# A change to a kernel

A Trainium2 kernel in raw Bass. Each change is traced through the code before it is run; then its result is given, and at the end why.

## The inputs

From the reference program:

~~~python
D_MODEL = 1024
BATCH = 1
SEQ = 256
DEPTH = 1
PLE_DIM = 256
D_CONF = D_MODEL // 2
D_SC = D_MODEL // 2
N_GROUPS_CONF = 8
N_GROUPS_SC = 8
CONF_KERNEL = 31
SC_KERNEL = 3
FFN_KERNEL = 3
D_FF = 2816
EPS = 1e-6
W_IN_COLS = 2 * D_CONF + 3 * D_SC + 2 * D_MODEL
HEAD_DIM = 64
SWA_Q_HEADS = 8
SWA_KV_HEADS = 2
SWA_GROUP = SWA_Q_HEADS // SWA_KV_HEADS
WINDOW = 128
DIFF_HEADS = 4
DIFF_V_DIM = 2 * HEAD_DIM
SWA_WIDTH = SWA_Q_HEADS * HEAD_DIM
DIFF_WIDTH = DIFF_HEADS * DIFF_V_DIM
MIX_WIDTH = SWA_WIDTH + DIFF_WIDTH
QA_COLS = SWA_Q_HEADS * HEAD_DIM
KA_COLS = SWA_KV_HEADS * HEAD_DIM
VA_COLS = SWA_KV_HEADS * HEAD_DIM
QB_COLS = DIFF_HEADS * 2 * HEAD_DIM
KB_COLS = DIFF_HEADS * 2 * HEAD_DIM
VB_COLS = DIFF_HEADS * DIFF_V_DIM
IN_COLS = QA_COLS + KA_COLS + VA_COLS + QB_COLS + KB_COLS + VB_COLS
Q_BLOCK = 128
D_FF_2 = 4 * D_MODEL
CONV_WIDTH = 3
_drawn_inputs = setup_inputs
def setup_inputs(seed=0):
    out = dict(first_inputs(seed))
    for name, value in second_inputs(seed + 1).items():
        if name != "x":
            out[name + "_2"] = value
    return out
def setup_inputs(seed=0):
    import zlib
    import numpy as np
    out = dict(_drawn_inputs(seed))
    spreads = {}
    factors = {'b_gate': 8.0,
     'ln_a_b': 4.768,
     'conv_f_b': 4.076,
     'g_ple': 5.335,
     'diff_lq1_2': 6.161,
     'diff_lk1_2': 5.218,
     'conv_b_2': 3.421,
     'diff_lq2_2': 64.0,
     'diff_lk2_2': 64.0}
    for name, (base, spread) in spreads.items():
        noise = np.random.default_rng([zlib.crc32(name.encode()), seed]).standard_normal(out[name].shape)
        drawn = base * np.exp(spread * noise) if base else spread * noise
        out[name] = __import__('jax').numpy.asarray(drawn.astype(out[name].dtype))
    for name, factor in factors.items():
        out[name] = (out[name] * factor).astype(out[name].dtype)
    return out
~~~

## The kernel

This version passes the check below. Parts that the changes do not touch are left out, as marked.

~~~python
import math
from contextlib import ExitStack
import numpy as np
import concourse.bass as bass
from concourse import mybir
P = 128
TOK = 256
D = 1024
DC = D // P
D_CONF = D_SC = 512
CK = D_CONF // P
TAPS_A, TAPS_B, TAPS_F = 31, 3, 3
# ... lines 13 to 17 left out
HD = 64
EPS = 1e-6
SWA_HEADS, DIFF_HEADS = 8, 4
LAMBDA_INIT = 0.8 - 0.6 * math.exp(-0.3 * 0)
MASKED = 1e30
# ... lines 23 to 46 left out
TILE0["out2"] = TILE0["in2"] + 18 + 5 + 3
TILE0["up2"] = TILE0["out2"] + 8
TILE0["down2"] = TILE0["up2"] + 2 * FC2
# ... lines 50 to 55 stand in the diff
             ("k_b", 3), ("v_b", 2), ("q_b", 3), ("v_b", 3)]
# ... lines 57 to 80 stand in the diff
            steps[at + 3]["y_chunks"] = [2, 3]
# ... lines 82 to 88 stand in the diff
BEGUN_WITH = [step["out2"][1] for step in STEPS if step["out2"]]
IN2_TILE = {}
for _step in STEPS:
    _tiles = [IN2_TILES[_step["unit"]]] if _step["unit"] is not None else []
    _y_tiles = [("y", _c) for _c in _step["y_chunks"][:1] if _c < LATE_Y]
    _v_tiles = [("v_T", _step["v_trans"])] if _step["v_trans"] is not None else []
# ... lines 95 to 97 left out
assert TILE0["in2"] + len(IN2_TILE) == TILE0["out2"]
CHUNK0 = {}
_n = 0
for _name, _chunks in [("h_in", DC), ("s", CK), ("a", CK), ("mix", DC), ("f", FC), ("y", DC), ("f2", FC2)]:
    CHUNK0[_name] = _n
# ... lines 103 to 122 left out
SCALED0 = {"in": 0, "up": IN_DEFERRED, "gate": IN_DEFERRED + 2 * FC,
           "up2": IN_DEFERRED + 2 * FC + DC}
# ... lines 125 to 130 stand in the diff
assert sum(CONV_STEPS[:LN_MEAN]) >= 2 * TAPS_A
def on_pool(u):
# ... lines 133 to 160 left out
SWA_ORDER = [h for j in range(4) for h in (j, j + 4)]
MAPS = [("swa", h, 0) for h in SWA_ORDER] + [("diff", h, m) for h in range(4) for m in range(2)]
DEN = []
for _kind, _, _m in MAPS:
    DEN.append((DEN[-1] if DEN else 0) + (2 if _m else 1))
def tile_release():
    r = {}
    for i in range(CK):
# ... lines 169 to 173 left out
        r[TILE0["a_out"] + i] = ("op_lo", CHUNK0["mix"] + 2 * i + 2)
    for n in range(2 * DC):
        r[20 + n] = ("gates_ready", n + 1)
    for c in range(DC):
# ... lines 178 to 180 left out
        r[TILE0["out2"] + c] = ("branch_ready", 4 + c + 1)
    for j in range(FC):
        r[TILE0["up"] + 2 * j] = ("taps_done", 2 * j + 2)
        r[TILE0["up"] + 2 * j + 1] = ("src_ready", CHUNK0["f"] + j + 1)
# ... lines 185 to 191 stand in the diff
def build(nc, d):
    f32, f32r = mybir.dt.float32, mybir.dt.float32r
    ALU, ACT, AX = mybir.AluOpType, mybir.ActivationFunctionType, mybir.AxisListType
    ds = bass.ds
    with ExitStack() as ctx:
        sem = lambda name: ctx.enter_context(nc.semaphore(name))
        at = [(nc.sbuf_base + 31) // 32 * 32]
# ... lines 199 to 201 left out
        def sb(name, shape, dt=f32, offset=None, past=0):
            size = 4 * math.prod(shape[1:])
            if offset is not None:
                return nc.alloc_sbuf_tensor_at(name, shape, dt, offset=offset)
            at[0] = aligned(at[0] - past, size) + past
            t = nc.alloc_sbuf_tensor_at(name, shape, dt, offset=at[0])
            at[0] += size
# ... lines 209 to 215 stand in the diff
        lexp = sb("lexp", [P, 2])
        neg_lam = sb("neg_lam", [P, 1])
# ... lines 218 to 243 left out
        src = [sb(f"src{i}", [P, TOK]) for i in range(2)]
# ... lines 245 to 247 left out
        at[0] = sq_at + 4 * TOK * SQ_RING
# ... lines 249 to 286 left out
        score = place("score", [P, N_SWA, 3 * PIECE])
        prob_T = [place(f"prob_T{i}", [P, 3 * P]) for i in range(2)]
        y_a, y_b = place("y_a", [P, 2, 512]), place("y_b", [P, 2, 512])
        y_hi, y_lo = place("y_hi", [P, DC, TOK], f32r), place("y_lo", [P, DC, TOK], f32r)
        neg_max = place("neg_max", [P, 16, 2])
        row_sum = place("row_sum", [P, 16, 2])
        rden = place("rden", [P, 16, 2])
        y_ss = place("y_ss", [P, 5, 2])
        y_ms, y_rstd = place("y_ms", [P, 5, 2]), place("y_rstd", [P, 5, 2])
        bank = [ctx.enter_context(nc.psum_tensor(f"bank{i}", [P, 512], f32)) for i in range(8)]
# ... lines 297 to 300 left out
        score_ps, probT_ps, pv_ps = [bank[6], bank[7]], bank[4], bank[5]
        def y_tile(c):
            if c >= LATE_Y:
                return late_y[(c - LATE_Y) % 2][:, 0:TOK]
            half = c % 2 if c < 4 else 0
# ... lines 306 to 311 stand in the diff
            return bank[UP2_BANKS[0]][:, TOK:] if name == "up2" else stat
        def rbc_of(name):
# ... lines 314 to 330 left out
        def block_cols(m):
            if m < N_SWA:
                return ((0, P + 1), (PIECE, 3 * PIECE - 2))
            return ((0, P), (P, 3 * P))
        def pieces(m):
            step = PIECE if m < N_SWA else P
            return score[:, m % N_SWA, 0:3 * step].rearrange("p (n k) -> p n k", n=3)[:, :, 0:P]
# ... lines 338 to 344 left out
        src_ready = sem("src_ready")
        first_in, first_hi, first_lo = sem("first_in"), sem("first_hi"), sem("first_lo")
        op_hi, op_lo = sem("op_hi"), sem("op_lo")
# ... lines 348 to 361 left out
        gg_ready = sem("gg_ready")
# ... lines 363 to 389 left out
        exp_done = sem("exp_done")
        pads_done = sem("pads_done")
        den_done = sem("den_done")
        trans_done = sem("trans_done")
        probT_done = sem("probT_done")
        pv_done = sem("pv_done")
        y_done = sem("y_done")
# ... lines 397 to 402 stand in the diff
        x_joined = sem("x_joined")
        half_done, o_ss_done = sem("half_done"), sem("o_ss_done")
# ... lines 405 to 409 left out
        def on_side(u):
            return u - UNIT0["out2"] in OUT2_SIDE
        def hi_of(u):
            return side_hi[u - UNIT0["out2"] - OUT2_SIDE[0]] if on_side(u) else w_hi[slot(u)]
# ... lines 414 to 421 left out
        def _(sp):
# ... lines 423 to 481 left out
        def _(pool):
# ... lines 483 to 507 left out
            def fill_pads():
                pool.wait_ge(unit_done, UNIT0["gate"])
                pool.wait_ge(const_in, 32)
                nc.gpsimd.memset(score[:, :, 2 * PIECE - 2:2 * PIECE], -MASKED).then_inc(pads_done, 1)
# ... lines 512 to 564 left out
            nc.gpsimd.tensor_tensor(rstd[:], mean_sq[:], minus_half[:, 0:4], ALU.pow
                                    ).then_inc(pow_step, 1)
# ... lines 567 to 578 stand in the diff
                    c = n - 3
                    if c == 0:
# ... lines 581 to 583 left out
                    nc.gpsimd.tensor_scalar(X[:, c, :], X[:, c, :], vcol("g_final", c), None,
                                            ALU.mult).then_inc(x_final, 1)
                    pool.wait_ge(x_final, 2 * c + 1)
                    nc.gpsimd.tensor_tensor(X[:, c, :], X[:, c, :], scales[:, 1, :], ALU.mult
# ... lines 588 to 618 left out
        def _(act):
            def round_unit(u, it=0, blocks=None):
# ... lines 621 to 623 left out
                if on_side(u):
                    act.wait_ge(unit_done, UNIT0["out2"])
                elif u >= RING:
                    act.wait_ge(unit_done, RING * it + (u - RING + 1))
                nc.scalar.activation(hi_of(u)[:, cols], raw[s][:, cols], ACT.Copy).then_inc(hi_ready, 1)
# ... lines 629 to 631 left out
            def square(name, c, source, scale=1.0):
# ... lines 633 to 648 left out
                nc.scalar.activation(to, source, ACT.Square, scale=scale).then_inc(sq_ready, 1)
            def gained(name, c, gain):
                nc.scalar.activation((h2_hi if name in ("in", "in2") else h_hi)[:, c, :],
                                     X[:, c, :], ACT.Copy, scale=gain).then_inc(h_hi_ready, 1)
# ... lines 653 to 656 left out
            def keep_scales(name, parts=1):
                act.wait_ge(rbc_ready, NORM[name] + 1)
                nc.scalar.activation(scales[:, 0:parts, :].rearrange("p s t -> p (s t)"),
                                     rbc_of(name)[:, 0:parts * TOK], ACT.Copy).then_inc(scales_ready, 1)
            def round_chunk(n, hi):
                act.wait_ge(src_ready, n + 1)
                nc.scalar.activation(hi, src[n % 2][:], ACT.Copy).then_inc(op_hi, 1)
# ... lines 664 to 712 left out
            def round_s(i):
                act.wait_ge(src_ready, CHUNK0["s"] + i + 1)
                nc.scalar.activation(s_hi[:, i, :], s_tile(i), ACT.Copy).then_inc(op_hi, 1)
# ... lines 716 to 731 left out
            for n in range(2 * DC):
# ... lines 733 to 742 left out
                nc.scalar.activation(g[:, c, :], in_tile(u), ACT.Sigmoid,
                                     bias=vcol("b_gate", b)).then_inc(gates_ready, 1)
# ... lines 745 to 771 left out
            for i in range(4):
                ahead(UNIT0["a_out"] + i)
                act.wait_ge(src_ready, CHUNK0["mix"] + 2 * i + 2)
                nc.scalar.activation(h2_hi[:, 2 * i:2 * i + 2, :].rearrange("p c t -> p (c t)"),
                                     bank[slot(TILE0["a_out"] + i)][:], ACT.Copy).then_inc(op_hi, 2)
            for c in range(DC):
# ... lines 778 to 784 stand in the diff
                nc.scalar.activation(ev[q][:], cg[q][:], ACT.Gelu_apprx_tanh).then_inc(gelu_ready, 1)
            def keep_x(b):
                act.wait_ge(xT_done, b + 1)
                for half in range(2):
                    nc.scalar.activation(X_tok[:, b, o_cols(half)], xT_ps[b][half][:], ACT.Copy
                                         ).then_inc(xT_kept, 1)
            def keep_branch_tok(b, half):
                act.wait_ge(branchT_done, b + 1)
                nc.scalar.activation(branch_tok[:, b, o_cols(half)], branch_ps[b][half][:], ACT.Copy,
                                     scale=post_rstd[:, b:b + 1]).then_inc(branchT_kept, 1)
            def feed_forward(name, it, value_conv, w, b, first=False, last_blocks=None, turn=0):
                base, n0 = UNIT0[name], FF_CHUNK0[name]
# ... lines 797 to 844 left out
            act.wait_ge(gg_ready, 1)
# ... lines 846 to 862 left out
            def copy_v(i):
                kind, h = V_TILES[i]
                act.wait_ge(vT_done, i + 1)
                to = v_a[:] if kind == "v_a" else v_b[:, :, P * h:P * (h + 1)]
                nc.scalar.activation(to, bank[slot(IN2_TILE["v_T", i])][:, 0:TOK].rearrange(
                    "p (b n) -> p b n", b=2), ACT.Copy).then_inc(v_ready, 1)
            def exps(m):
                act.wait_ge(negmax_done, 2 * (m + 1))
                for b, (lo, hi) in enumerate(block_cols(m)):
                    nc.scalar.activation(score[:, m % N_SWA, lo:hi], score[:, m % N_SWA, lo:hi],
                                         ACT.Exp, bias=neg_max[:, m, b:b + 1],
                                         accum_out=row_sum[:, m, b:b + 1]).then_inc(exp_done, 1)
            def copy_prob_T(m):
                act.wait_ge(trans_done, m + 1)
                if m >= 2:
                    act.wait_ge(pv_done, m - 1)
# ... lines 879 to 894 stand in the diff
                    keep_scales("final", 2)
                    act.wait_ge(lam_step, 2)
                    nc.scalar.activation(lexp[:], lsum[:], ACT.Exp).then_inc(lam_exp, 1)
                if step["v_trans"] is not None:
                    copy_v(step["v_trans"])
                if step["trans"] is not None:
# ... lines 901 to 910 stand in the diff
                    ahead(UNIT0["in2"] + n)
            def keep_branch(name, norm, c, unit, gain):
                act.wait_ge(unit_done, unit + 1)
                source = out2_tile(c)
                square(norm, c, source)
                nc.scalar.activation(branch[:, c, :], source, ACT.Copy, scale=vcol(gain, c)
                                     ).then_inc(branch_ready, 1)
            for c in range(DC):
                u = UNIT0["out2"] + c
# ... lines 920 to 955 left out
        def _(dve):
# ... lines 957 to 968 left out
            def gained_rest(name, c, gain):
                hi, lo = (h2_hi, h2_lo) if name in ("in", "in2") else (h_hi, h_lo)
# ... lines 971 to 974 left out
            def add_squares(name):
                for c in range(1, DC - 1):
# ... lines 977 to 980 left out
                    nc.vector.tensor_tensor(sumsq[:, 0, :], sq[(n - 1) % SQ_RING][:],
                                            sumsq[:, 0, :], ALU.add).then_inc(sum_ready, 1)
# ... lines 983 to 1004 left out
            def scale_tile(name, n, t, u, it=0, turn=0):
# ... lines 1006 to 1009 left out
                nc.vector.tensor_tensor(tile, tile, scales[:, 0, :], ALU.mult).then_inc(scaled, 1)
            def src_free(n):
                if n >= 2:
                    dve.wait_ge(op_lo, n - 1)
            def rest_of_chunk(n, hi, lo):
                dve.wait_ge(op_hi, n + 1)
                nc.vector.tensor_tensor(lo, src[n % 2][:], hi.bitcast(f32), ALU.subtract
                                        ).then_inc(op_lo, 1)
# ... lines 1018 to 1067 left out
            def in_sources(first):
                for c in (first, first + 1):
                    n = CHUNK0["h_in"] + c
                    src_free(n)
                    nc.vector.scalar_tensor_tensor(src[n % 2][:], X[:, c, :], g_first[:, c:c + 1],
                                                   rbc[:, 0:TOK], ALU.mult, ALU.mult
                                                   ).then_inc(src_ready, 1)
# ... lines 1075 to 1096 left out
            dve.wait_ge(src_ready, CHUNK0["h_in"] + DC)
# ... lines 1098 to 1106 left out
            def rest_s(i):
                dve.wait_ge(op_hi, CHUNK0["s"] + i + 1)
                nc.vector.tensor_tensor(s_lo[:, i, :], s_tile(i), s_hi[:, i, :].bitcast(f32),
                                        ALU.subtract).then_inc(op_lo, 1)
            for i in range(CK):
                for r in range(3):
                    u = 8 + 3 * i + r
                    ahead(u)
                    if r == 1:
                        dve.wait_ge(sig_ready, CK + i + 1)
                        dve.wait_ge(unit_done, u + 1)
                        nc.vector.tensor_tensor(cv_pad[:, i, TAPS_B - 1:], in_tile(u),
                                                ev[i][:], ALU.mult).then_inc(pad_ready, 1)
                    if r == 2:
                        dve.wait_ge(sconv_step, 3 * i + 3)
                        dve.wait_ge(unit_done, u + 1)
                        nc.vector.tensor_tensor(s_tile(i), s_tile(i), sconv[:, i % 2, :], ALU.mult
                                                ).then_inc(src_ready, 1)
# ... lines 1125 to 1127 left out
                    if r == 1:
# ... lines 1129 to 1133 left out
                        for tap in (0, 1):
                            dve.wait_ge(sconv_step, 3 * i + 1 + tap)
                            nc.vector.scalar_tensor_tensor(sc if tap == 0 else sconv[:, i % 2, :],
                                                           cv_pad[:, i, tap:tap + TOK],
                                                           vcol("conv_b_w", 3 * i + tap), sc,
                                                           ALU.mult, ALU.add).then_inc(sconv_step, 1)
# ... lines 1140 to 1152 left out
            for c in range(CK):
                nc.vector.tensor_tensor(conv[:, c, :], conv[:, c, :], rbc[:, 0:TOK],
                                        ALU.subtract).then_inc(ln_step, 1)
# ... lines 1156 to 1164 left out
            def affine(c):
                dve.wait_ge(ln_step, CK + c + 1)
                nc.vector.tensor_scalar(tmp[c][:], conv[:, c, :], vcol("ln_a_g", c),
                                        vcol("ln_a_b", c), ALU.mult, ALU.add).then_inc(affine_done, 1)
            def silu_chunk(c):
# ... lines 1170 to 1173 left out
                nc.vector.tensor_tensor(src[n % 2][:], tmp[c][:], ev[c][:], ALU.mult
                                        ).then_inc(src_ready, 1)
# ... lines 1176 to 1197 left out
            for i in range(4):
                ahead(UNIT0["ple"] + i)
# ... lines 1200 to 1205 stand in the diff
            dve.wait_ge(lam_step, 1)
            nc.vector.reduce_sum(lsum[:], lprod[:], axis=AX.X).then_inc(lam_step, 1)
            def pair_of(tile, i):
                return tile[:, 2 * i:2 * i + 2, :].rearrange("p c t -> p (c t)")
            def gated(i):
# ... lines 1211 to 1213 left out
                nc.vector.tensor_tensor(tile, tile, pair_of(gate_a, i), ALU.mult).then_inc(mix_step, 1)
            def mixed(i):
                dve.wait_ge(mix_step, 4 + i + 1)
                tile = bank[slot(TILE0["a_out"] + i)][:]
                nc.vector.tensor_tensor(tile, tile, pair_of(mix, i), ALU.add).then_inc(src_ready, 2)
            def rest_mixed(i):
                dve.wait_ge(op_hi, CHUNK0["mix"] + 2 * i + 2)
                nc.vector.tensor_tensor(pair_of(h2_lo, i), bank[slot(TILE0["a_out"] + i)][:],
                                        pair_of(h2_hi, i).bitcast(f32), ALU.subtract
                                        ).then_inc(op_lo, 2)
# ... lines 1224 to 1231 left out
            def add_to_x(name, c, source, wait):
# ... lines 1233 to 1244 left out
            def rest_of_hidden(n0, j, q):
                dve.wait_ge(op_hi, j + (n0 + 1))
                nc.vector.tensor_tensor(f_lo[:, ds(j, 1), :], src[q][:],
                                        f_hi[:, ds(j, 1), :].bitcast(f32), ALU.subtract
                                        ).then_inc(op_lo, 1)
            def tap(name, k, tile, c, source, col, w):
# ... lines 1251 to 1254 left out
                nc.vector.scalar_tensor_tensor(c[:, k:TOK], source[:, 0:TOK - k],
                                               vcol(w, 3 * col + (2 - k)), c[:, k:TOK],
                                               ALU.mult, ALU.add).then_inc(taps_done, 1)
            def value_tap(name, k, j, q, w, turn):
                tap(name, k, 2 * j + 1, cv[q], ff_tile(name, 2 * q + 1, turn), 2 * j + 1, w)
            def multiply(name, j, q, value_conv):
# ... lines 1261 to 1267 left out
                dve.wait_ge(op_lo, j + (FF_CHUNK0[name] - 1))
                nc.vector.tensor_tensor(src[q][:], value, ev[q][:], ALU.mult
                                        ).then_inc(src_ready, 1)
            def feed_forward(name, it, value_conv, w, first=False, last_blocks=None, turn=0):
                base, t0, n0 = UNIT0[name], TILE0[name], FF_CHUNK0[name]
# ... lines 1273 to 1338 left out
            def copy_out(tile, unit):
                kind, i = tile
                source = bank[slot(IN2_TILE[tile])]
                dve.wait_ge(unit_done, UNIT0["in2"] + unit + 1)
                dve.wait_ge(scales_ready, SCALES["final"])
                scale = HD ** -0.5 if kind[0] == "q" else 1.0
# ... lines 1345 to 1349 left out
                nc.vector.scalar_tensor_tensor(to, source[:, 0:TOK], scale, scales[:, 0, :],
                                               ALU.mult, ALU.mult).then_inc(copied, 1)
            def biased_max(m):
                kind, h, _ = MAPS[m]
# ... lines 1354 to 1358 left out
                if m >= N_SWA:
                    dve.wait_ge(trans_done, m - N_SWA + 1)
                nc.vector.scalar_tensor_tensor(
# ... lines 1362 to 1364 left out
                    ALU.mult, ALU.add).then_inc(bias_done, 1)
                dve.wait_ge(bias_done, m + 1)
                for b, (lo, hi) in enumerate(block_cols(m)):
                    nc.vector.tensor_reduce(neg_max[:, m, b:b + 1], score[:, m % N_SWA, lo:hi],
                                            axis=AX.X, op=ALU.max, negate=True).then_inc(negmax_done, 1)
            def denominators(m):
                kind, h, part = MAPS[m]
                dve.wait_ge(exp_done, 2 * (m + 1))
                nc.vector.reciprocal(rden[:, m, :], row_sum[:, m, :]).then_inc(den_done, 1)
                if part == 0:
                    return
                dve.wait_ge(den_done, DEN[m - 1] + 1)
                dve.wait_ge(lam_step, 3)
# ... lines 1378 to 1423 stand in the diff
                if n == 0:
                    mean_square("final")
                if n < 3:
                    ahead(UNIT0["in2"] + n)
                if n == 4:
                    dve.wait_ge(lam_exp, 1)
                    nc.vector.scalar_tensor_tensor(neg_lam[:], lexp[:, 1:2], LAMBDA_INIT,
                                                   lexp[:, 0:1], ALU.subtract, ALU.subtract
# ... lines 1432 to 1458 stand in the diff
                    ahead(UNIT0["in2"] + n - 1)
            def scale_branch(c):
                nc.vector.tensor_tensor(tmp[c % 4][:], branch[:, c, :], rbc[:, 0:TOK], ALU.mult
                                        ).then_inc(res_step, 1)
            for c in range(1 + len(OUT2_SIDE), DC):
                ahead(UNIT0["out2"] + c)
# ... lines 1465 to 1481 left out
            for n in range(1, DC // 2):
# ... lines 1483 to 1485 left out
                nc.vector.tensor_tensor(both, sq_pair[n - 1][:], both, ALU.add).then_inc(pair_sum, 1)
# ... lines 1487 to 1491 left out
            def with_gain(half, b):
                dve.wait_ge(o_ss_done, 2 * half + b + 1)
                nc.vector.tensor_tensor(o_gain[:, b, o_cols(half)], o_tile(half, b)[:],
                                        post_gain[:, o_cols(half)], ALU.mult).then_inc(o_gained, 1)
            def o_mean_square(b):
                dve.wait_ge(o_ss_done, 2 + b + 1)
                nc.vector.tensor_scalar(o_ms[:, b:b + 1], o_ss[:, b, 0:1], o_ss[:, b, 1:2], EPS,
                                        ALU.add, ALU.add).then_inc(o_ms_done, 1)
            def add_result(b, half):
                dve.wait_ge(o_gained, 2 * half + b + 1)
                nc.vector.scalar_tensor_tensor(X_tok[:, b, o_cols(half)], o_gain[:, b, o_cols(half)],
                                               o_rstd[:, b:b + 1], X_tok[:, b, o_cols(half)],
                                               ALU.mult, ALU.add).then_inc(out_ready, 1)
            def join_x(n):
# ... lines 1506 to 1508 left out
                nc.vector.tensor_tensor(X_tok[:, b, o_cols(half)], X_tok[:, b, o_cols(half)],
                                        branch_tok[:, b, o_cols(half)], ALU.add).then_inc(x_joined, 1)
# ... lines 1511 to 1538 left out
        sems = dict(pad_ready=pad_ready, sig_ready=sig_ready, src_ready=src_ready,
# ... lines 1540 to 1543 left out
        def _(pe):
# ... lines 1545 to 1658 left out
            for u in range(24):
# ... lines 1660 to 1669 left out
                hi, lo = (h2_hi, h2_lo) if early else (h_hi, h_lo)
# ... lines 1671 to 1783 left out
            def score_part(m, b):
                kind, h, part = MAPS[m]
# ... lines 1786 to 1794 left out
            def score_pair(m):
                kind, h, _ = MAPS[m]
                pe.wait_ge(copied, COPIED["q_a", h % 4] if kind == "swa" else COPIED["q_b", h])
                if m >= 2:
                    pe.wait_ge(bias_done, m)
                score_part(m, 0)
                score_part(m + 1, 1)
# ... lines 1802 to 1809 stand in the diff
                    last = nc.tensor.transpose(probT_ps[:, n * P:(n + 1) * P], source[:, n, :],
# ... lines 1811 to 1824 stand in the diff
                nc.tensor.matmul(pv_ps[:, width:2 * width], pt[:, P:2 * P], v[:, 0, cols],
                                 start=True, stop=False)
                nc.tensor.matmul(pv_ps[:, width:2 * width], pt[:, 2 * P:3 * P], v[:, 1, cols],
                                 start=False, stop=True).then_inc(pv_done, 1)
            def y_transposes(c):
                if ("y", c) in IN2_TILE:
                    bank_free(IN2_TILE["y", c])
                elif c < LATE_Y:
                    pass
# ... lines 1834 to 1840 stand in the diff
                    last = nc.tensor.transpose(y_tile(c)[:, b * P:(b + 1) * P], y, ident[:])
                last.then_inc(yT_done, 1)
            def out2_part(i, first, end):
                u, t = UNIT0["out2"] + i, TILE0["out2"] + i
# ... lines 1845 to 1853 stand in the diff
                                first == 0, end == DC, chunk_ready("y"), (hi_of(u), lo_of(u)))
                if end == DC:
                    last.then_inc(unit_done, 1)
            for n, step in enumerate(STEPS):
# ... lines 1858 to 1865 stand in the diff
                elif n > 1 and step["unit"] is not None:
                    project(step["unit"])
                if n != LATE_STEP:
                    for c in step["y_chunks"]:
                        y_transposes(c)
                if step["pv"] is not None:
                    value_product(step["pv"])
                if step["v_trans"] is not None:
                    transpose_v(step["v_trans"])
                if step["trans"] is not None:
                    transposes(step["trans"])
                if step["pair"] is not None:
                    score_pair(step["pair"])
# ... lines 1879 to 1887 stand in the diff
            for i in range(OUT2_BEGUN + 1, DC):
                out2_part(i, 0, DC)
# ... lines 1890 to 1945 left out
            for half in range(2):
# ... lines 1947 to 1949 left out
                for r in range(by_unit):
                    u, end = UNIT0["down2"] + 16 * half + r, r == FC2 // 2 - 1
                    unit_here(u)
                    if half == 0:
                        for k in (2 * r, 2 * r + 1):
                            pe.wait_ge(*chunk_ready("f2")(k))
# ... lines 1956 to 1981 left out
def kernel(**inputs):
# ... lines 1983 to 2017 left out
    swa = np.concatenate([diag, np.where(q < k, P + q - k, MASKED), diag], axis=1)
    diff = np.concatenate([diag, P + q - k, diag], axis=1)
# ... lines 2020 to 2038 left out
~~~

## The check

Each version is built for the chip and then run in the instruction-level simulator with its race detector on. The run must end, and the outputs must be finite and agree with the reference within bounds. A version can fail by a data race, a semaphore race, a deadlock, NaN or inf, wrong values, a read of memory that it has not written, or a refusal by the build. The simulator fills memory that was never written with NaN and refuses most reads of bytes that still belong to an earlier tile. The race detector takes semaphore waits and drains, with what follows from them, as order. Queue order serves between TensorE's matmuls and transposes, except in the row-tile case below; on another engine it does not order a compute instruction's write after an earlier compute instruction's read, whatever the distance. It also counts as data races, when nothing orders them, two engines on one PSUM bank and 32-partition quadrant, reads included; two matmuls from different row tiles of one tiling mode into one bank and quadrant; and two Pool instructions in which different Q7 cores both read or both write the same 16 partitions, the cores being counted from each operand's start partition. A wait on an engine's compute instruction covers its earlier compute instructions. Most reads of SBUF or PSUM bytes last written under another tensor's name are refused, padding included.

## Change 1, to the kernel above

~~~diff
--- before.py
+++ after.py
@@ -50,6 +50,8 @@
 UP2_BANKS = [(TILE0["up2"] + n) % RING for n in (0, 1)] + [4, 5] + \
     [(TILE0["up2"] + n) % RING for n in (2, 3)] + [6, 7]
 N_MAPS, N_SWA = 16, 8
+N_DIFF = (N_MAPS - N_SWA) // 2
+N_PROB = N_SWA + N_DIFF
 PIECE = P + 2
 IN2_TILES = [("k_a", 0), ("q_a", 0), ("v_a", 0), ("q_a", 1), ("q_a", 2), ("q_a", 3), ("k_b", 0),
              ("q_b", 0), ("k_b", 1), ("q_b", 1), ("v_b", 0), ("k_b", 2), ("v_b", 1), ("q_b", 2),
@@ -57,24 +59,29 @@
 COPIED = {tile: n + 1 for n, tile in enumerate(IN2_TILES)}
 V_TILES = [tile for tile in IN2_TILES if tile[0][0] == "v"]
 LATE_Y = 5
-LATE_STEP = 16
+LATE_STEP = None
 OUT2_BEGUN = 4
 OUT2_SIDE = (4, 5)
 def make_steps():
     steps = [dict(unit=u if u < len(IN2_TILES) else None, copies=[], v_trans=None, pair=None,
-                  score=None, trans=None, pv=None, y_sum=None, y_scale=None, y_chunks=[], out2=None)
-             for u in range(23)]
+                  score=None, den=None, trans=None, pv=None, y_sum=None, y_scale=None, y_chunks=[], out2=None)
+             for u in range(24)]
     for u, tile in enumerate(IN2_TILES):
         at = max(u, 2)
         steps[at]["copies"].append((tile, u))
         if tile in V_TILES:
             steps[at + (2 if tile[0] == "v_a" else 1)]["v_trans"] = V_TILES.index(tile)
     for m in range(N_MAPS):
-        steps[m + 3]["score"], steps[m + 4]["trans"], steps[m + 5]["pv"] = m, m, m
+        steps[m + 3]["score"], steps[m + 4]["den"] = m, m
+        if m < N_SWA:
+            steps[m + 4]["trans"], steps[m + 5]["pv"] = m, m
+        elif m % 2 == 1:
+            t = N_SWA + (m - N_SWA) // 2
+            steps[m + 5]["trans"], steps[m + 6]["pv"] = t, t
         if m % 2 == 0:
             steps[m + 3]["pair"] = m
     for i in range(5):
-        at = (7 if i == 0 else 7 + 2 * i) + 5
+        at = 12 if i == 0 else 13 + 2 * i
         steps[at]["y_sum"], steps[at + 1]["y_scale"] = i, i
         steps[at + 2]["y_chunks"] = [0, 1] if i == 0 else [3 + i]
         if i == 0:
@@ -82,7 +89,7 @@
     there = 0
     for n, step in enumerate(steps):
         if 0 <= n - len(IN2_TILES) < OUT2_BEGUN:
-            step["out2"] = (n - len(IN2_TILES), there)
+            step["out2"] = (n - len(IN2_TILES), there - len(steps[n - 1]["y_chunks"]))
         there += len(step["y_chunks"])
     return steps
 STEPS = make_steps()
@@ -125,6 +132,7 @@
 TAP0 = {"up": 0, "up2": FC}
 TAPS_DONE0 = {"up": 0, "up2": 2 * FC}
 GELU0 = {"up": 0, "up2": FC}
+SRC_BEFORE = {CHUNK0["f"]: CHUNK0["f"], CHUNK0["f2"]: CHUNK0["f2"] - DC}
 FF_CHUNK0 = {"up": CHUNK0["f"], "up2": CHUNK0["f2"]}
 CONV_STEPS = [0 if u < 8 else (2, 1, 2)[(u - 8) % 3] if u < 20 else 3 if u < LN_MEAN else 0
               for u in range(36)]
@@ -185,7 +193,7 @@
     for t in range(2 * FC2):
         r[TILE0["up2"] + t] = ("taps_done", TAPS_DONE0["up2"] + 2 * t + 2)
     for tile, t in IN2_TILE.items():
-        r[t] = ("src_ready", CHUNK0["y"] + tile[1] + (2 if tile[1] < 4 else 1)) if tile[0] == "y" else \
+        r[t] = ("op_lo", CHUNK0["y"] + tile[1] + (2 if tile[1] < 4 else 1)) if tile[0] == "y" else \
             ("v_ready", tile[1] + 1) if tile[0] == "v_T" else ("copied", COPIED[tile])
     return r
 RELEASE = tile_release()
@@ -209,7 +217,7 @@
             return t
         vec = sb("vec", [P, N_VEC])
         ident = sb("ident", [P, P])
-        gg = sb("gg", [P, DC])
+        gg, subln_gain = sb("gg", [P, DC]), sb("subln_gain", [P, 1])
         g_first = sb("g_first", [P, DC])
         ones_over = sb("ones_over", [P, P + 3])
         lsum = sb("lsum", [P, 2])
@@ -306,6 +314,8 @@
             return bank[IN2_TILE["y", c - half] % RING][:, half * TOK:(half + 1) * TOK]
         def vcol(name, i):
             return vec[:, ds(COL[name] + i, 1)]
+        def y_gain(c):
+            return vcol("swa_out_g_2", c) if c < 4 else subln_gain[:]
         xT_ps = [[bank[6], bank[7]], [bank[n] for n in UP2_BANKS[0:2]]]
         branch_ps = [[bank[n] for n in UP2_BANKS[4:6]], [bank[n] for n in UP2_BANKS[6:8]]]
         def stat_of(name):
@@ -397,6 +407,7 @@
         y_ss_done = sem("y_ss_done")
         y_ms_done, y_rstd_done, y_norm = sem("y_ms_done"), sem("y_rstd_done"), sem("y_norm")
         yT_done = sem("yT_done")
+        first_scaled, diff_joined = sem("first_scaled"), sem("diff_joined")
         post_gain_in = sem("post_gain_in")
         xT_done, xT_kept = sem("xT_done"), sem("xT_kept")
         branchT_done, branchT_kept = sem("branchT_done"), sem("branchT_kept")
@@ -567,12 +578,20 @@
             pool.wait_ge(pow_step, 1)
             nc.gpsimd.tensor_tensor(rstd_in2[:], rstd[:, 0:2], rstd[:, 2:4], ALU.mult
                                     ).then_inc(rstd_ready, 1)
+            def scale_first(m):
+                pool.wait_ge(den_done, DEN[m])
+                for b, (lo, hi) in enumerate(block_cols(m)):
+                    nc.gpsimd.tensor_scalar(score[:, m % N_SWA, lo:hi], score[:, m % N_SWA, lo:hi],
+                                            rden[:, m, b:b + 1], None, ALU.mult
+                                            ).then_inc(first_scaled, 1)
             for n, step in enumerate(STEPS):
                 if step["y_scale"] is not None:
                     i = step["y_scale"]
                     pool.wait_ge(y_ms_done, i + 1)
                     nc.gpsimd.tensor_tensor(y_rstd[:, i, :], y_ms[:, i, :], minus_half[:, 0:2],
                                             ALU.pow).then_inc(y_rstd_done, 1)
+                if step["den"] is not None and step["den"] >= N_SWA and step["den"] % 2 == 0:
+                    scale_first(step["den"])
                 if 0 < n <= len(IN2_TILES):
                     rest_of_unit(UNIT0["in2"] + n + LEAD)
                 if 3 <= n < 3 + DC:
@@ -778,7 +797,7 @@
                 ahead(UNIT0["o"] + c)
                 gained_and_squared("up", "up", c, vcol("g_ffn", c))
             def round_hidden(n0, j, q):
-                act.wait_ge(src_ready, j + (n0 + 1))
+                act.wait_ge(src_ready, j + (SRC_BEFORE[n0] + 1))
                 nc.scalar.activation(f_hi[:, ds(j, 1), :], src[q][:], ACT.Copy).then_inc(op_hi, 1)
             def gelu(name, j, q, per_pair):
                 act.wait_ge(taps_done, 2 * per_pair * j + (TAPS_DONE0[name] + 2))
@@ -879,16 +898,28 @@
                 nc.scalar.activation(prob_T[m % 2][:], probT_ps[:, 0:3 * P], ACT.Copy
                                      ).then_inc(probT_done, 1)
             def y_squares(i):
-                act.wait_ge(y_done, 2 * (8 if i == 0 else 8 + 2 * i))
+                if i == 0:
+                    act.wait_ge(y_done, 2 * N_SWA)
+                else:
+                    act.wait_ge(pv_done, N_SWA + i)
                 for b in range(2):
-                    part = y_a[:, b, :] if i == 0 else y_b[:, b, P * (i - 1):P * i]
+                    part = y_a[:, b, :] if i == 0 else pv_ps[:, b * P:(b + 1) * P]
                     if 2 * i + b:
                         act.wait_ge(y_ss_done, 2 * i + b)
                     nc.scalar.activation(y_sq[:, 0:part.shape[-1]], part, ACT.Square,
                                          accum_out=y_ss[:, i, b:b + 1]).then_inc(y_ss_done, 1)
+            def round_y(c):
+                act.wait_ge(yT_done, (c // 2 * 2 + 2) if c < 4 else c + 1)
+                nc.scalar.activation(y_hi[:, c, :], y_tile(c), ACT.Copy, scale=y_gain(c)).then_inc(op_hi, 1)
+            def y_scaled(i):
+                act.wait_ge(y_rstd_done, i + 1)
+                for b in range(2):
+                    nc.scalar.activation(y_b[:, b, P * (i - 1):P * i], pv_ps[:, b * P:(b + 1) * P],
+                                         ACT.Copy, scale=y_rstd[:, i, b:b + 1]).then_inc(y_norm, 1)
+            act.wait_ge(gg_ready, 2)
             for n, step in enumerate(STEPS):
                 for c in step["y_chunks"] if n != LATE_STEP else []:
-                    round_chunk(CHUNK0["y"] + c, y_hi[:, c, :])
+                    round_y(c)
                 if n < 3:
                     ahead(UNIT0["in2"] + n)
                 if n == 2:
@@ -901,10 +932,12 @@
                     copy_prob_T(step["trans"])
                 if 3 <= n < len(IN2_TILES) + len(OUT2_SIDE):
                     ahead(UNIT0["in2"] + n)
+                if step["y_scale"]:
+                    y_scaled(step["y_scale"])
                 if step["score"] is not None:
                     exps(step["score"])
                 for c in step["y_chunks"] if n == LATE_STEP else []:
-                    round_chunk(CHUNK0["y"] + c, y_hi[:, c, :])
+                    round_y(c)
                 if step["y_sum"] is not None:
                     y_squares(step["y_sum"])
                 if n == len(IN2_TILES) + len(OUT2_SIDE):
@@ -1200,6 +1233,8 @@
             nc.vector.tensor_tensor(gg[:], vec[:, COL["g_final"]:COL["g_final"] + DC],
                                     vec[:, COL["attn_pre_g_2"]:COL["attn_pre_g_2"] + DC], ALU.mult
                                     ).then_inc(gg_ready, 1)
+            nc.vector.tensor_scalar(subln_gain[:], vcol("diff_subln_g_2", 0), 1.0 - LAMBDA_INIT, None,
+                                    ALU.mult).then_inc(gg_ready, 1)
             dve.wait_ge(const_in, 32)
             nc.vector.tensor_tensor(lprod[:], lqk[:, 0:4:2, :], lqk[:, 1:4:2, :], ALU.mult
                                     ).then_inc(lam_step, 1)
@@ -1378,46 +1413,34 @@
                 nc.vector.tensor_scalar(rden[:, m, :], rden[:, m, :], neg_lam[:, 0:1], None,
                                         ALU.mult).then_inc(den_done, 1)
             def scaled_output(m):
-                kind, h, part = MAPS[m]
+                _, h, _ = MAPS[m]
                 dve.wait_ge(pv_done, m + 1)
                 dve.wait_ge(den_done, DEN[m])
                 for b in range(2):
-                    if kind == "swa":
-                        nc.vector.tensor_scalar(y_a[:, b, HD * h:HD * (h + 1)],
-                                                pv_ps[:, HD * b:HD * (b + 1)],
-                                                rden[:, m, b:b + 1], None, ALU.mult
-                                                ).then_inc(y_done, 1)
-                    else:
-                        y, pv = y_b[:, b, P * h:P * (h + 1)], pv_ps[:, P * b:P * (b + 1)]
-                        if part == 0:
-                            nc.vector.tensor_scalar(y, pv, rden[:, m, b:b + 1], None, ALU.mult
-                                                    ).then_inc(y_done, 1)
-                        else:
-                            dve.wait_ge(y_done, 2 * m)
-                            nc.vector.scalar_tensor_tensor(y, pv, rden[:, m, b:b + 1], y, ALU.mult,
-                                                           ALU.add).then_inc(y_done, 1)
+                    nc.vector.tensor_scalar(y_a[:, b, HD * h:HD * (h + 1)], pv_ps[:, HD * b:HD * (b + 1)],
+                                            rden[:, m, b:b + 1], None, ALU.mult).then_inc(y_done, 1)
+            def join(m):
+                dve.wait_ge(den_done, DEN[m])
+                dve.wait_ge(first_scaled, m - N_SWA + 1)
+                for b, (lo, hi) in enumerate(block_cols(m)):
+                    second = score[:, m % N_SWA, lo:hi]
+                    nc.vector.scalar_tensor_tensor(second, second, rden[:, m, b:b + 1],
+                                                   score[:, (m - 1) % N_SWA, lo:hi], ALU.mult, ALU.add
+                                                   ).then_inc(diff_joined, 1)
             def y_mean_square(i):
                 dve.wait_ge(y_ss_done, 2 * (i + 1))
                 nc.vector.tensor_scalar(y_ms[:, i, :], y_ss[:, i, :], 1.0 / (512 if i == 0 else P),
                                         EPS, ALU.mult, ALU.add).then_inc(y_ms_done, 1)
-            def y_scaled(i):
-                dve.wait_ge(y_rstd_done, i + 1)
+            def swa_scaled():
+                dve.wait_ge(y_rstd_done, 1)
                 for b in range(2):
-                    y = y_a[:, b, :] if i == 0 else y_b[:, b, P * (i - 1):P * i]
-                    nc.vector.tensor_scalar(y, y, y_rstd[:, i, b:b + 1], None, ALU.mult
-                                            ).then_inc(y_norm, 1)
-            def y_gained(c):
-                n = CHUNK0["y"] + c
-                dve.wait_ge(yT_done, (c // 2 * 2 + 2) if c < 4 else c + 1)
-                src_free(n)
-                source = y_tile(c)
-                if c < 4:
-                    nc.vector.tensor_scalar(src[n % 2][:], source, vcol("swa_out_g_2", c), None,
-                                            ALU.mult).then_inc(src_ready, 1)
-                else:
-                    nc.vector.tensor_scalar(src[n % 2][:], source, vcol("diff_subln_g_2", 0),
-                                            1.0 - LAMBDA_INIT, ALU.mult, ALU.mult
-                                            ).then_inc(src_ready, 1)
+                    nc.vector.tensor_scalar(y_a[:, b, :], y_a[:, b, :], y_rstd[:, 0, b:b + 1], None,
+                                            ALU.mult).then_inc(y_norm, 1)
+            def rest_of_y(c):
+                dve.wait_ge(op_hi, CHUNK0["y"] + c + 1)
+                nc.vector.scalar_tensor_tensor(y_lo[:, c, :], y_tile(c), y_gain(c),
+                                               y_hi[:, c, :].bitcast(f32), ALU.mult, ALU.subtract
+                                               ).then_inc(op_lo, 1)
             for n, step in enumerate(STEPS):
                 if step["y_scale"] is not None:
                     y_mean_square(step["y_scale"])
@@ -1432,27 +1455,21 @@
                                                    ).then_inc(lam_step, 1)
                 for tile, unit in step["copies"]:
                     copy_out(tile, unit)
-                if n != LATE_STEP:
-                    for c in step["y_chunks"]:
-                        y_gained(c)
-                if step["trans"] is not None:
-                    denominators(step["trans"])
-                if step["pv"] is not None:
+                if step["den"] is not None:
+                    denominators(step["den"])
+                    if step["den"] >= N_SWA and step["den"] % 2 == 1:
+                        join(step["den"])
+                if step["pv"] is not None and step["pv"] < N_SWA:
                     scaled_output(step["pv"])
-                if step["y_scale"] is not None and n >= LATE_STEP:
-                    y_scaled(step["y_scale"])
                 for c in step["y_chunks"] if n != LATE_STEP else []:
-                    rest_of_chunk(CHUNK0["y"] + c, y_hi[:, c, :], y_lo[:, c, :])
+                    rest_of_y(c)
                 if step["score"] is not None:
                     biased_max(step["score"])
                 if n == LATE_STEP:
                     for c in step["y_chunks"]:
-                        y_gained(c)
-                if n == LATE_STEP:
-                    for c in step["y_chunks"]:
-                        rest_of_chunk(CHUNK0["y"] + c, y_hi[:, c, :], y_lo[:, c, :])
-                if step["y_scale"] is not None and n < LATE_STEP:
-                    y_scaled(step["y_scale"])
+                        rest_of_y(c)
+                if step["y_scale"] == 0:
+                    swa_scaled()
                 if 3 <= n <= len(IN2_TILES) + 1:
                     ahead(UNIT0["in2"] + n)
                 if n == len(IN2_TILES) + 3:
@@ -1802,8 +1819,12 @@
                 score_part(m, 1).then_inc(score_done, 1)
                 score_part(m + 1, 0).then_inc(score_done, 1)
             def transposes(m):
-                pe.wait_ge(exp_done, 2 * (m + 1))
-                source = pieces(m)
+                if m < N_SWA:
+                    pe.wait_ge(exp_done, 2 * (m + 1))
+                    source = pieces(m)
+                else:
+                    pe.wait_ge(diff_joined, 4 * (m - N_SWA + 1) // 2)
+                    source = pieces(2 * m - N_SWA + 1)
                 if m >= 1:
                     pe.wait_ge(probT_done, m)
                 for n in range(3):
@@ -1811,14 +1832,16 @@
                                                ident[:])
                 last.then_inc(trans_done, 1)
             def value_product(m):
-                kind, h, _ = MAPS[m]
+                kind, h = MAPS[m][:2] if m < N_SWA else ("diff", m - N_SWA)
                 width = HD if kind == "swa" else P
                 cols = slice(HD * (h // 4), HD * (h // 4) + HD) if kind == "swa" \
                     else slice(P * h, P * (h + 1))
                 v = v_a if kind == "swa" else v_b
                 pe.wait_ge(v_ready, 1 if kind == "swa" else h + 2)
                 pe.wait_ge(probT_done, m + 1)
-                if m >= 1:
+                if m > N_SWA:
+                    pe.wait_ge(y_norm, 2 * (m - N_SWA) + 2)
+                elif m >= 1:
                     pe.wait_ge(y_done, 2 * m)
                 pt = prob_T[m % 2]
                 nc.tensor.matmul(pv_ps[:, 0:width], pt[:, 0:P], v[:, 0, cols], start=True, stop=True)
@@ -1834,7 +1857,7 @@
                 elif c < LATE_Y + 2:
                     pe.wait_ge(bias_done, N_MAPS - 1 + c - LATE_Y)
                 else:
-                    pe.wait_ge(src_ready, CHUNK0["y"] + c - 1)
+                    pe.wait_ge(op_lo, CHUNK0["y"] + c - 1)
                 pe.wait_ge(y_norm, 2 if c < 4 else 2 * (c - 3) + 2)
                 for b in range(2):
                     y = (y_a if c < 4 else y_b)[:, b, (c % 4) * P:(c % 4 + 1) * P]
@@ -1845,9 +1868,9 @@
                 if first == 0:
                     unit_here(u)
                     if i == OUT2_SIDE[0]:
-                        pe.wait_ge(probT_done, N_MAPS)
+                        pe.wait_ge(probT_done, N_PROB)
                     elif i == OUT2_SIDE[1]:
-                        pe.wait_ge(y_done, 2 * N_MAPS)
+                        pe.wait_ge(y_norm, 2 * N_DIFF + 2)
                     else:
                         bank_free(t)
                 last = products(out2_tile(i), slot(u), first, range(first, end), y_hi, y_lo,
@@ -1858,8 +1881,12 @@
                 if n >= len(IN2_TILES) and step["out2"] is not None:
                     i, chunks = step["out2"]
                     out2_part(i, 0, chunks)
+                if n == len(STEPS) - 2:
+                    for i in (0, 1):
+                        out2_part(i, BEGUN_WITH[i], DC - 2)
                 if n == len(STEPS) - 1:
-                    out2_part(0, BEGUN_WITH[0], DC - 1)
+                    for i in range(OUT2_BEGUN):
+                        out2_part(i, max(BEGUN_WITH[i], DC - 2 if i < 2 else 0), DC - 1)
                 if n == 0:
                     first_pair("in2", h2_hi, h2_lo, deferred_rounded("in2"), deferred_ready("in2"),
                                norm="final", late=4)
@@ -1879,9 +1906,6 @@
                 if n == LATE_STEP:
                     for c in step["y_chunks"]:
                         y_transposes(c)
-            for i in range(1, OUT2_BEGUN):
-                if BEGUN_WITH[i] < DC - 1:
-                    out2_part(i, BEGUN_WITH[i], DC - 1)
             out2_part(OUT2_SIDE[0], 0, DC - 1)
             for i in range(OUT2_BEGUN + 1):
                 out2_part(i, DC - 1, DC)
~~~

### Trace

1. The hunks.
- Constants: `N_DIFF` = 4, `N_PROB` = 12, `LATE_STEP` = None.
- `make_steps`: 24 steps, new key `den`; differential `trans` and `pv` once per pair; `y_sum` and `out2` counts shift.
- `SRC_BEFORE`: `src_ready` base without the y chunks.
- `tile_release`: y tiles released on `op_lo`.
- `subln_gain` [128,1], `y_gain`, semaphores `first_scaled`, `diff_joined`.
- Pool: `scale_first` scales `score` in place.
- ACT: `round_hidden` wait; `y_squares` and `y_scaled` read `pv_ps` (bank 5); `round_y` reads `y_tile`; wait on `gg_ready` 2.
- DVE: writes `subln_gain`; new `join`, `swa_scaled`, `rest_of_y`; `y_gained` removed.
- PE: `transposes`, `value_product`, `y_transposes`, `out2_part` waits; out2 tail moved into steps 22 and 23.

2. The schedule. `IN2_TILES` has 18 entries. `score` and `den` of map m fall at m+3 and m+4. Differential m = 9, 11, 13, 15 give t = 8..11, `trans` at 14, 16, 18, 20, `pv` at 15, 17, 19, 21. `y_sum` i falls at 12, 15, 17, 19, 21, `y_scale` one later. Chunks: [0,1] at 14, [2,3] at 15, 4 at 17, 5 at 19, 6 at 21, 7 at 23.

3. Reuse of `score` slots. `biased_max(m)` for m ≥ 8 waits `trans_done >= m - N_SWA + 1`, at most 8, which are still the SWA transposes. Each slot is reused once only, so that wait keeps its meaning. `pair` 14 at step 17 waits `bias_done` 14, unchanged.

4. `scale_first(8)`. `DEN` = 1..8, 9, 11, 12, 14, 15, 17, 18, 20. It waits `den_done >= 9`; `denominators(8)` waited `exp_done >= 18`, so the exps are ordered before it. The operands are SBUF, which Pool may access. Its two instructions start at partition 0 and cover disjoint columns (0,128) and (128,384), so each core keeps its own partitions. Slot 0 columns 258:260 were written by Pool in `fill_pads`, but that memset precedes the SWA work through `pads_done`, whose wait is in omitted lines.

5. `join(9)`. It waits `den_done >= 11` (the `neg_lam` scaling) and `first_scaled >= 9 - 8 + 1` = 2, both increments of `scale_first(8)`; `join(15)` waits 8 of 8. The result is rden0·P0 + (−λ·rden1)·P1, the same sum as before by linearity. `transposes(8)` waits `4 * 1 // 2` = 2 and reads `pieces(9)`; `transposes(11)` waits 8 and reads `pieces(15)`. Counts and slots agree.

6. Bank 5. `value_product(8)` takes the `elif`: `y_done >= 16`, all SWA reads. `y_squares(1)` waits `pv_done >= 9`. `y_scaled(1)` on ACT waits `y_rstd_done >= 2`, which follows `y_ss_done >= 4`. `y_norm`: `swa_scaled` gives 1, 2 at DVE step 13, `y_scaled(i)` ends at 2+2i. Could ACT's increments come before DVE's? `y_scaled(1)` depends on `y_mean_square(1)`, issued on DVE at step 16 after `swa_scaled`, and a wait on it covers earlier DVE instructions. `value_product(9)` waits 4, `value_product(11)` waits 8, the out2 side wait 10: each is the last ACT read of bank 5. PE step 17 needs ACT step 16, which needs DVE and Pool step 16; none needs PE 17, so no cycle forms.

7. y tiles in PSUM. `round_y(0)` waits `yT_done >= 2`; `rest_of_y(0)` waits `op_hi >= y+1`. Chunks 0 and 1 share a bank: `bank[IN2_TILE["y", c - half] % RING][:, half * TOK:...]`. ACT issues `round_y(0)`, then `round_y(1)`, whose only wait, `yT_done >= 2`, is already met. DVE `rest_of_y(0)` reads `y_tile(0)` once `op_hi` reaches y+1, while ACT `round_y(1)` reads `y_tile(1)` in the other half of the same bank, on all 128 partitions. Does any wait order the two? `round_y(1)` waits on nothing from DVE, and `rest_of_y(0)` waits only on `round_y(0)`. The DVE waits earlier in step 14 are `unit_done` (PE; step-14 projection), `scales_ready` (ACT, step 2), `exp_done >= 22` for `denominators(10)`, and `y_scale` is None there. `exps(10)` is ACT step 13, before `round_y`. `copy_out` at step 14 waits on PE's `project(14)`, issued before `y_transposes`; the release it waits on concerns an older tile. `pv` is None at 14. So nothing places `round_y(1)` before `rest_of_y(0)`. The Trainium skill, "PSUM — Partial Sum Buffer", states that a ScalarE read with a VectorE read on one bank and quadrant collides, disjoint columns included. Before the change only DVE read these tiles, in `y_gained`. This is an unordered pair at step 14.

8. Step 15, chunks 2 and 3. DVE runs `denominators(11)` first, waiting `exp_done >= 24`, from ACT step 14, which precedes `round_y(2)`. `rest_of_y(2)` therefore meets `round_y(3)` in the same way. Chunks 4 to 7 are single, with ACT then DVE ordered by `op_hi`.

9. Release counts. `op_lo >= y + c + 2` for a pair covers `rest_of_y(1)`, which follows `round_y(1)`. For chunk 7, `op_lo >= y+6` is `rest_of_y(5)`, the earlier user of `late_y[0]`. Both hold.

10. `src_ready` loses 8 increments. `round_hidden` uses `SRC_BEFORE`: f2 − 8. `multiply` waits `op_lo`, whose count still includes the y chunks. Any other waits on `src_ready` inside `feed_forward` would be in omitted lines.

11. `subln_gain`. Written on DVE with `gg_ready` 2; ACT waits 2. DVE's read in `rest_of_y(4)` follows `op_hi`, which carries ACT's wait. Both increments come from one engine. Growth is 4 bytes plus alignment.

12. out2 counts. `there` is 4 at step 17 and 5 at 18, 19; 6 at 20, 21. i=0 at 18: 5−1 = 4; i=1: 5−0 = 5; i=2 at 20: 6−1 = 5; i=3: 6. Step 22 runs i = 0, 1 to 6; step 23 runs from 6, 6, 5, 6 to 7, before `y_transposes(7)`; the tail adds chunk 7. Every chunk is covered once, and `unit_done` order is unchanged.

13. Weighing. Counts, values and operand memories hold in the printed lines. The one fault found is the ACT read in `round_y(1)` against the DVE read in `rest_of_y(0)` on one bank, unordered by any semaphore regardless of schedule, first at step 14 and again at step 15. The detector counts two engines on a bank and quadrant, reads included, so the forecast is a data race.

Verdict before the run: it fails with a data race (chance of passing: 10 in 100).

### Result

The version failed with a data race.

~~~text
PsumBankConflict: PSUM bank conflict (core 0): DVE READ(bank2) and the earlier Activation READ(bank2) both use PSUM bank 2, partitions 0-31, and nothing orders them: the earlier instruction is Activation instruction #388 and engine DVE is only synchronized with Activation instructions through #387.
Prior Instruction I-1731 : ACT Activation wait:S[yT_done]>=2 out=[dt.float32r@y_hi_151_set+256:[[2048, 128], [1, 256]]] in=[dt.float32@bank2_set+256:[[512, 128], [1, 256]], 0, dt.float32@vec_49_set+293:[[569, 128], [1, 1]], 0] func=ActivationFunctionType.Copy  update:S[op_hi]++1
Current Instruction I-3519 : DVE TensorScalarPtr wait:S[op_hi]>=47 out=[dt.float32r@y_lo_152_set:[[2048, 128], [1, 256]]] in=[dt.float32@bank2_set:[[512, 128], [1, 256]], dt.float32@vec_49_set+292:[[569, 128], [1, 1]], dt.float32@y_hi_151_set:[[2048, 128], [1, 256]]] op0=AluOpType.mult reverse0=False op1=AluOpType.subtract reverse1=False apply_transpose=False is_tensor_scalar_addr=False is_scalar_tensor_tensor=True is_tensor_tensor_scan=False negate_second_output=False  update:S[op_lo]++1
~~~

## Trying a fix

Steps 7 and 8 found it: the ACT instruction reading `bank2_set+256` is `round_y(1)`; the DVE one waiting `op_hi` 47 = 46 + 1 is `rest_of_y(0)`, covered only through #387. Each paired chunk must wait for both roundings; this one count mends chunks 0 to 3.

~~~diff
--- before.py
+++ after.py
@@ -1438,5 +1438,5 @@
                                             ALU.mult).then_inc(y_norm, 1)
             def rest_of_y(c):
-                dve.wait_ge(op_hi, CHUNK0["y"] + c + 1)
+                dve.wait_ge(op_hi, CHUNK0["y"] + ((c // 2 * 2 + 2) if c < 4 else c + 1))
                 nc.vector.scalar_tensor_tensor(y_lo[:, c, :], y_tile(c), y_gain(c),
                                                y_hi[:, c, :].bitcast(f32), ALU.mult, ALU.subtract
~~~

Chunks 0 and 1 now wait for 48, chunks 2 and 3 for 50, so both ACT reads of a shared bank precede either DVE read. ACT issues the two roundings back to back on an already met `yT_done`, needing nothing from DVE between them, so no cycle forms. Chunks 4 to 7 keep their counts. Later differential steps, memory overlaps and left-out `src_ready` waits could still hide a second fault, yet the printed counts agree, so passing is likelier than not. Chance of passing: 73 in 100.

The patched version passed the check.

The run confirms that the pair's count closes the conflict and that no further fault shows in the simulator; the patched version was not run on a chip. It cures the fault: only the waits of chunks 0 and 2 rise, since chunks 1 and 3 already waited for the full pair. It gives up just the overlap that collided, and keeps the rest of the change.

## Why change 1 failed

The rule comes from the check's description and from the Trainium skill, "PSUM — Partial Sum Buffer": two engines on one bank and quadrant at the same time collide, read against read and disjoint columns included. In the passing kernel `y_gained` on DVE read these tiles, while ACT's `round_chunk` read `src` in SBUF. By the same page, an overlap on a chip raises `PSUM_COLLISION` and colliding readers mostly get wrong data (not run).

The trace in hindsight. Step 7 decided it. Step 8's second instance, `rest_of_y(2)` against `round_y(3)`, is not in the printed message, which names one conflict alone; the patched version closes it with the same line. Steps 4 and 10 rested on left-out lines (the wait on `pads_done`, the lines of `feed_forward`). The patched version differs in one wait, and its pass settles those doubts for the simulator's check, not for the chip.

To carry over. When a change moves a PSUM read to a second engine, check whether neighbouring tiles share the bank: every access of one engine to that bank and quadrant must be ordered, before or after, against every access of the other, not just against the one to the same tile. Here the DVE wait gives that order; a wait on ACT for the DVE read between the two roundings would give it too.
